# Rework of the layer-1 modulation sums and of the second output-weight split inside layer 0's output projection

A Trainium2 kernel in Tile, reviewed for correctness before it was run.

## The reference

~~~python
import jax, jax.numpy as jnp
from jax import lax
import numpy as np
D_MODEL = 1024
BATCH = 1
SEQ = 512
DEPTH = 2
GRID_W = 64
CTX_LEN = 256
N_Q_HEADS = 8
N_KV_HEADS = 2
HEAD_DIM = 64
ATTN_WIDTH = N_Q_HEADS * HEAD_DIM
KV_WIDTH = N_KV_HEADS * HEAD_DIM
Q_BLOCK = 128
ROPE_THETA = 10000.0
POOL_WINDOWS = (2, 4, 8, 16)
N_POOL_GROUPS = 4
POOL_GROUP_DIM = 128
POOL_WIDTH = N_POOL_GROUPS * POOL_GROUP_DIM
MIX_IN_WIDTH = ATTN_WIDTH + 2 * KV_WIDTH + POOL_WIDTH
MIX_OUT_WIDTH = ATTN_WIDTH + POOL_WIDTH
CONV_WIDTH = D_MODEL
CONV_K = 3
N_EXPERTS = 16
EXPERT_FF = 1024
CAPACITY_FACTOR = 2
NORM_EPS = 1e-6
DEEPNORM_ALPHA = (2 * DEPTH) ** 0.25
DEEPNORM_BETA = (8 * DEPTH) ** -0.25
kernel_name = 'hybrid_flow_trunk_gqa_pool_shortconv_ecmoe'
def _layer_norm(x, g, b):
    xf = x.astype(jnp.float32)
    mu = jnp.mean(xf, axis=-1, keepdims=True)
    xc = xf - mu
    var = jnp.mean(xc * xc, axis=-1, keepdims=True)
    y = xc * lax.rsqrt(var + NORM_EPS) * g.astype(jnp.float32) + b.astype(jnp.float32)
    return y.astype(x.dtype)
def _rms_norm(x, g):
    xf = x.astype(jnp.float32)
    y = xf * lax.rsqrt(jnp.mean(xf * xf, axis=-1, keepdims=True) + NORM_EPS)
    return (y * g.astype(jnp.float32)).astype(x.dtype)
def _modulation(cond, w, b):
    m = (cond @ w + b)[:, None, :]
    return jnp.split(m, 6, axis=-1)
def _modulate(h, shift, scale):
    return h * (1.0 + scale) + shift
def _post_norm(h, branch, g, b):
    return _layer_norm(DEEPNORM_ALPHA * h + branch, g, b)
def _axial_rope_tables(rows):
    row = jnp.broadcast_to(jnp.arange(rows, dtype=jnp.float32)[:, None], (rows, GRID_W)).reshape(-1)
    col = jnp.broadcast_to(jnp.arange(GRID_W, dtype=jnp.float32)[None, :], (rows, GRID_W)).reshape(-1)
    axis_dim = HEAD_DIM // 2
    inv_freq = ROPE_THETA ** (-jnp.arange(0, axis_dim, 2, dtype=jnp.float32) / axis_dim)
    ang = jnp.concatenate([row[:, None] * inv_freq, col[:, None] * inv_freq], axis=-1)
    return jnp.cos(ang), jnp.sin(ang)
def _apply_rope(x, cos, sin):
    xf = x.astype(jnp.float32).reshape(x.shape[:-1] + (HEAD_DIM // 2, 2))
    x0, x1 = xf[..., 0], xf[..., 1]
    c = cos[None, :, None, :]
    s = sin[None, :, None, :]
    out = jnp.stack([x0 * c - x1 * s, x0 * s + x1 * c], axis=-1).reshape(x.shape)
    return out.astype(x.dtype)
def _blocked_attention(q, k, v):
    b, lq = q.shape[:2]
    grp = N_Q_HEADS // N_KV_HEADS
    nb = lq // Q_BLOCK
    qb = q.reshape(b, nb, Q_BLOCK, N_KV_HEADS, grp, HEAD_DIM).transpose(1, 0, 2, 3, 4, 5)
    scale = HEAD_DIM ** -0.5
    def one_block(qi):
        s = jnp.einsum('bqhgd,bkhd->bhgqk', qi, k, preferred_element_type=jnp.float32) * scale
        p = jax.nn.softmax(s, axis=-1)
        return jnp.einsum('bhgqk,bkhd->bqhgd', p.astype(v.dtype), v)
    o = lax.map(one_block, qb)
    return o.transpose(1, 0, 2, 3, 4, 5).reshape(b, lq, ATTN_WIDTH)
def _pool_branch(p, w_grp, p_scale):
    b, l, _ = p.shape
    pf = p.astype(jnp.float32)
    cs = jnp.concatenate([jnp.zeros((b, 1, POOL_WIDTH), jnp.float32), jnp.cumsum(pf, axis=1)], axis=1)
    t = jnp.arange(l)
    means = []
    for g, w in enumerate(POOL_WINDOWS):
        lo = jnp.maximum(t - w // 2, 0)
        hi = jnp.minimum(t + w // 2, l)
        seg = cs[:, :, g * POOL_GROUP_DIM:(g + 1) * POOL_GROUP_DIM]
        cnt = (hi - lo).astype(jnp.float32)[None, :, None]
        means.append((seg[:, hi] - seg[:, lo]) / cnt)
    pooled = (jnp.concatenate(means, axis=-1) - pf).astype(p.dtype)
    pooled = pooled.reshape(b, l, N_POOL_GROUPS, POOL_GROUP_DIM)
    out = jnp.einsum('blgc,gcd->blgd', pooled, w_grp).reshape(b, l, POOL_WIDTH)
    return out * p_scale
def _split_mix_in(h):
    return jnp.split(h, [ATTN_WIDTH, ATTN_WIDTH + KV_WIDTH, ATTN_WIDTH + 2 * KV_WIDTH], axis=-1)
def _attn_pool_mixer(u_lat, u_ctx, cos, sin, w_in, q_g, k_g, w_grp, p_scale, w_out, ctx_out):
    b, s, _ = u_lat.shape
    lc = u_ctx.shape[1]
    q, k, v, p = _split_mix_in(u_lat @ w_in)
    q = _apply_rope(_rms_norm(q.reshape(b, s, N_Q_HEADS, HEAD_DIM), q_g), cos, sin)
    k = _apply_rope(_rms_norm(k.reshape(b, s, N_KV_HEADS, HEAD_DIM), k_g), cos, sin)
    v = v.reshape(b, s, N_KV_HEADS, HEAD_DIM)
    if ctx_out:
        qc, kc, vc, pc = _split_mix_in(u_ctx @ w_in)
    else:
        kc, vc = jnp.split(u_ctx @ w_in[:, ATTN_WIDTH:ATTN_WIDTH + 2 * KV_WIDTH], 2, axis=-1)
    kc = _rms_norm(kc.reshape(b, lc, N_KV_HEADS, HEAD_DIM), k_g)
    vc = vc.reshape(b, lc, N_KV_HEADS, HEAD_DIM)
    k_all = jnp.concatenate([kc, k], axis=1)
    v_all = jnp.concatenate([vc, v], axis=1)
    a_lat = _blocked_attention(q, k_all, v_all)
    y_lat = jnp.concatenate([a_lat, _pool_branch(p, w_grp, p_scale)], axis=-1) @ w_out
    y_ctx = None
    if ctx_out:
        qc = _rms_norm(qc.reshape(b, lc, N_Q_HEADS, HEAD_DIM), q_g)
        a_ctx = _blocked_attention(qc, kc, vc)
        y_ctx = jnp.concatenate([a_ctx, _pool_branch(pc, w_grp, p_scale)], axis=-1) @ w_out
    return y_lat, y_ctx
def _short_conv_mixer(u, w_in, conv_w, w_out):
    b_gate, c_gate, x_in = jnp.split(u @ w_in, 3, axis=-1)
    z = lax.conv_general_dilated(c_gate * x_in, conv_w[:, None, :], window_strides=(1,),
                                 padding=((CONV_K // 2, CONV_K // 2),),
                                 dimension_numbers=('NWC', 'WIO', 'NWC'),
                                 feature_group_count=CONV_WIDTH)
    return (b_gate * z) @ w_out
def _expert_choice_ffn(u, w_router, w_g, w_u, w_d):
    b, n, _ = u.shape
    cap = CAPACITY_FACTOR * n // N_EXPERTS
    logits = jnp.einsum('bnd,de->ben', u, w_router, preferred_element_type=jnp.float32)
    aff = jax.nn.softmax(logits, axis=1)
    gate, idx = lax.top_k(aff, cap)
    bidx = jnp.arange(b)[:, None, None]
    xe = u[bidx, idx]
    hg = jnp.einsum('becd,edf->becf', xe, w_g)
    hu = jnp.einsum('becd,edf->becf', xe, w_u)
    ye = jnp.einsum('becf,efd->becd', jax.nn.silu(hg) * hu, w_d) * gate[..., None].astype(u.dtype)
    return jnp.zeros_like(u).at[bidx, idx].add(ye)
def setup_inputs(seed: int = 0) -> dict:
    key = jax.random.key(seed)
    ks = jax.random.split(key, 24)
    f32 = jnp.float32
    n_even = (DEPTH + 1) // 2
    n_odd = DEPTH // 2
    def dense(k, shape, fan_in, mult=1.0):
        return jax.random.normal(k, shape, f32) * (mult * fan_in ** -0.5)
    def gain(k, shape):
        return 1.0 + 0.02 * jax.random.normal(k, shape, f32)
    def small(k, shape):
        return 0.02 * jax.random.normal(k, shape, f32)
    return {
        'x': jax.random.normal(ks[0], (BATCH, SEQ, D_MODEL), f32),
        'c': jax.random.normal(ks[1], (BATCH, D_MODEL), f32),
        'ctx': jax.random.normal(ks[2], (BATCH, CTX_LEN, D_MODEL), f32),
        'c_ctx': jax.random.normal(ks[3], (D_MODEL,), f32),
        'w_mod': dense(ks[4], (DEPTH, D_MODEL, 6 * D_MODEL), D_MODEL, 0.5),
        'b_mod': 0.01 * jax.random.normal(ks[5], (DEPTH, 6 * D_MODEL), f32),
        'ln_mix_g': gain(ks[6], (DEPTH, D_MODEL)),
        'ln_mix_b': small(ks[7], (DEPTH, D_MODEL)),
        'ln_ffn_g': gain(ks[8], (DEPTH, D_MODEL)),
        'ln_ffn_b': small(ks[9], (DEPTH, D_MODEL)),
        'w_mix_in': dense(ks[10], (n_even, D_MODEL, MIX_IN_WIDTH), D_MODEL),
        'q_norm_g': gain(ks[11], (n_even, HEAD_DIM)),
        'k_norm_g': gain(ks[12], (n_even, HEAD_DIM)),
        'w_pool_grp': dense(ks[13], (n_even, N_POOL_GROUPS, POOL_GROUP_DIM, POOL_GROUP_DIM), POOL_GROUP_DIM),
        'pool_scale': gain(ks[14], (n_even, POOL_WIDTH)),
        'w_mix_out': dense(ks[15], (n_even, MIX_OUT_WIDTH, D_MODEL), MIX_OUT_WIDTH, DEEPNORM_BETA),
        'w_conv_in': dense(ks[16], (n_odd, D_MODEL, 3 * CONV_WIDTH), D_MODEL),
        'conv_w': dense(ks[17], (n_odd, CONV_K, CONV_WIDTH), CONV_K),
        'w_conv_out': dense(ks[18], (n_odd, CONV_WIDTH, D_MODEL), CONV_WIDTH, DEEPNORM_BETA),
        'w_router': dense(ks[19], (DEPTH, D_MODEL, N_EXPERTS), D_MODEL),
        'w_exp_gate': dense(ks[20], (DEPTH, N_EXPERTS, D_MODEL, EXPERT_FF), D_MODEL),
        'w_exp_up': dense(ks[21], (DEPTH, N_EXPERTS, D_MODEL, EXPERT_FF), D_MODEL),
        'w_exp_down': dense(ks[22], (DEPTH, N_EXPERTS, EXPERT_FF, D_MODEL), EXPERT_FF, DEEPNORM_BETA),
    }
def reference(x, c, ctx, c_ctx, w_mod, b_mod, ln_mix_g, ln_mix_b, ln_ffn_g, ln_ffn_b,
              w_mix_in, q_norm_g, k_norm_g, w_pool_grp, pool_scale, w_mix_out,
              w_conv_in, conv_w, w_conv_out,
              w_router, w_exp_gate, w_exp_up, w_exp_down):
    rows = x.shape[1] // GRID_W
    cos, sin = _axial_rope_tables(rows)
    cond_lat = jax.nn.silu(c)
    cond_ctx = jax.nn.silu(c_ctx)[None, :]
    h_lat, h_ctx = x, ctx
    for layer in range(DEPTH):
        is_even = layer % 2 == 0
        ctx_out = any(j % 2 == 0 for j in range(layer + 1, DEPTH))
        ctx_in = is_even or ctx_out
        m_lat = _modulation(cond_lat, w_mod[layer], b_mod[layer])
        u_lat = _modulate(h_lat, m_lat[0], m_lat[1])
        u_ctx = None
        if ctx_in:
            m_ctx = _modulation(cond_ctx, w_mod[layer], b_mod[layer])
            u_ctx = _modulate(h_ctx, m_ctx[0], m_ctx[1])
        if is_even:
            e = layer // 2
            y_lat, y_ctx = _attn_pool_mixer(u_lat, u_ctx, cos, sin, w_mix_in[e], q_norm_g[e], k_norm_g[e],
                                            w_pool_grp[e], pool_scale[e], w_mix_out[e], ctx_out)
        else:
            o = layer // 2
            y_lat = _short_conv_mixer(u_lat, w_conv_in[o], conv_w[o], w_conv_out[o])
            y_ctx = _short_conv_mixer(u_ctx, w_conv_in[o], conv_w[o], w_conv_out[o]) if ctx_out else None
        h_lat = _post_norm(h_lat, m_lat[2] * y_lat, ln_mix_g[layer], ln_mix_b[layer])
        f_lat = _expert_choice_ffn(_modulate(h_lat, m_lat[3], m_lat[4]), w_router[layer],
                                   w_exp_gate[layer], w_exp_up[layer], w_exp_down[layer])
        h_lat = _post_norm(h_lat, m_lat[5] * f_lat, ln_ffn_g[layer], ln_ffn_b[layer])
        if ctx_out:
            h_ctx = _post_norm(h_ctx, m_ctx[2] * y_ctx, ln_mix_g[layer], ln_mix_b[layer])
            f_ctx = _expert_choice_ffn(_modulate(h_ctx, m_ctx[3], m_ctx[4]), w_router[layer],
                                       w_exp_gate[layer], w_exp_up[layer], w_exp_down[layer])
            h_ctx = _post_norm(h_ctx, m_ctx[5] * f_ctx, ln_ffn_g[layer], ln_ffn_b[layer])
    return h_lat
_drawn_inputs = setup_inputs
def setup_inputs(seed=0):
    import zlib
    import numpy as np
    out = dict(_drawn_inputs(seed))
    spreads = {}
    factors = {'ctx': 8.0,
     'c_ctx': 7.531,
     'b_mod': 8.0,
     'q_norm_g': 8.0,
     'k_norm_g': 8.0,
     'pool_scale': 8.0}
    for name, (base, spread) in spreads.items():
        noise = np.random.default_rng([zlib.crc32(name.encode()), seed]).standard_normal(out[name].shape)
        drawn = base * np.exp(spread * noise) if base else spread * noise
        out[name] = __import__('jax').numpy.asarray(drawn.astype(out[name].dtype))
    for name, factor in factors.items():
        out[name] = (out[name] * factor).astype(out[name].dtype)
    return out
~~~

## The kernel before

This version passed the check below.

Parts that the change does not touch are left out, as marked.

~~~python
from contextlib import ExitStack
import numpy as np
import concourse.bass as bass
import concourse.tile as tile
from concourse import mybir
F32 = mybir.dt.float32
F32R = mybir.dt.float32r
BF16 = mybir.dt.bfloat16
AF = mybir.ActivationFunctionType
ALU = mybir.AluOpType
AX = mybir.AxisListType
PSUM = bass.MemoryType.PSUM
P = 128
D = 1024
KO = D // P
S = 512
TT = S // P
C = 256
NH = 8
NKV = 2
HD = 64
KH = KO // 2
KEYS = S + C
KT = KEYS // P
NE = 16
CAP = 64
EPS = 1e-6
ALPHA = (2 * 2) ** 0.25
WIN = (2, 4, 8, 16)
NEG = -1.0
BIG = 3.0e38
PAD = 8
PW = S + 2 * PAD
_C = {}
# ... lines 35 to 40 left out
NCONST = _const_layout()
NROPE, NSELB, NINV = 2 * TT * HD, P, 4 * 16
# ... lines 43 to 70 left out
_V = {}
# ... lines 72 to 78 left out
NVEC = _vec_layout()
# ... lines 80 to 136 left out
SHARED = (11,)
TN = dict(
# ... lines 139 to 146 left out
class Trunk:
# ... lines 148 to 158 left out
    def block(self, b, dt=F32, n=4096):
        self.n += 1
        return (self.x8 if b in (8, 9) else self.base).tile([P, n], dt, tag=f"B{b}" if isinstance(b, int) else b, name=f"blk{b}_{self.n}", bufs=1)
    def load(self, b, src, n, parts=1):
# ... lines 163 to 166 left out
        return t
    def next_load(self, b):
        if b in (8, 9) and not any(it and it[0][:2] == f"d{self.layer}" for it in self.queue):
            if b == 8:
# ... lines 171 to 185 left out
    def rows(self):
        return self.base.tile([P, 512], F32, name="rows", tag="rows")
    def split(self, hi, lo, src, eng=None):
        nc = self.nc
        nc.scalar.copy(hi, src)
        (eng or nc.vector).tensor_tensor(lo, src, hi.bitcast(F32), ALU.subtract)
    def mm3(self, out, ah, al, bh, bl, start, stop):
        mm = self.nc.tensor.matmul
# ... lines 194 to 196 left out
    def rsqrt(self, r, v, pool):
        nc = self.nc
        n = list(v.shape)
        t = pool.tile(n, F32, name="rs_t", tag="rs_t", bufs=2)
# ... lines 201 to 212 left out
    def ln_row(self, i, dst, scale):
        nc = self.nc
        sel = self.pick[:, 8 * i:8 * i + 8]
        for h in range(2):
            p_b = self.bank(name="p_gb")
            for j in range(4):
                q = 4 * h + j
                nc.tensor.matmul(p_b[:, j * P:j * P + P], sel[:, q:q + 1].to_broadcast([P, P]),
                                 self.lnr, start=True, stop=True)
            nc.scalar.activation(dst[h], p_b, AF.Copy, scale=scale)
    def residual(self, tt, gb):
# ... lines 224 to 229 left out
    def bank(self, tag="sc", shape=(P, 512), name="p"):
        return self.ps.tile(list(shape), F32, tag=tag, name=f"{name}_{tag}", bufs=4 if tag == "sc" else 1)
    def busy(self, n, first=False):
# ... lines 233 to 235 left out
        for _ in range(n):
            self.nc.tensor.matmul(self.idle, c.to_broadcast([P, P]), c.to_broadcast([P, 512]), start=True, stop=True)
    def mod_a(self, W, R, rows):
        nc = self.nc
        W = W.rearrange("p (k n) -> p k n", k=KO)
# ... lines 241 to 244 left out
    def mod_cols(self, layer, g, j, rows, pc, dst, sel):
        nc = self.nc
        for b in range(4):
            nc.tensor.matmul(pc[:, 2 * b:2 * b + 2], rows[:, b * P:(b + 1) * P], sel,
                             start=True, stop=True)
        bias = self.vv("bcol").rearrange("p (l i k) -> p l i k", l=2, i=6)[:, layer, 3 * g:3 * g + 2, 2 * j:2 * j + 2]
        p4 = pc[:, 0:8].rearrange("p (t k s) -> p s t k", t=2, k=2)
        for s in range(dst.shape[1]):
            nc.vector.tensor_tensor(dst[:, s, :, 2 * j:2 * j + 2], p4[:, s], bias, ALU.add)
    def mod_item(self, layer, i, misc, dve=False, pool=None, kp=0, bufs=2):
        nc = self.nc
        name = f"m{layer}_{i}"
        st = {}
        def first():
            W, b = self.w[name]
            st["rows"] = self.rows()
            self.mod_a(W, misc("mod_R"), st["rows"])
            self.next_load(b)
        def sums(k0, k1):
            W, b = self.w[name]
            W = W.rearrange("p (k n) -> p k n", k=KO)
            if k0 == 0:
                st["rows"] = self.rows() if kp in (0, KO) else pool.tile([P, 512], F32, name="m_acc", bufs=bufs)
            a = st["rows"]
            for k in range(k0, k1):
                c = self.cond[:, k, 0:1]
                if k < kp:
                    t = pool.tile([P, 512], F32, name="m_tmp") if k else a
                    nc.gpsimd.tensor_tensor(t, W[:, k], c.to_broadcast([P, 512]), ALU.mult)
                    if k:
                        nc.gpsimd.tensor_tensor(a, a, t, ALU.add)
                elif k == 0:
                    nc.vector.tensor_scalar(a, W[:, k], c, None, ALU.mult)
                else:
                    nc.vector.scalar_tensor_tensor(a, W[:, k], c, a, ALU.mult, ALU.add)
            if k1 == KO:
                self.next_load(b)
        def both(i):
            W, b = self.w[name]
            W = W.rearrange("p (k n) -> p k n", k=KO)
            if i:
                nc.vector.tensor_tensor(st["rows"], st["rows"], W[:, 0], ALU.add)
                self.next_load(b)
                return
            a = st["rows"] = self.rows()
            for k in range(KH):
                nc.gpsimd.tensor_tensor(W[:, k], W[:, k], self.cond[:, k, 0:1].to_broadcast([P, 512]), ALU.mult)
# ... lines 292 to 298 left out
        def share(i):
            W, b = self.w[name]
            W = W.rearrange("p (k n) -> p k n", k=KO)
            if i == 0:
                st["rows"] = pool.tile([P, 512], F32, name="m_acc", bufs=bufs)
            a = st["rows"]
            if i == KH:
                nc.vector.tensor_tensor(a, a, W[:, 0], ALU.add)
                self.next_load(b)
                return
            nc.gpsimd.tensor_tensor(W[:, i], W[:, i], self.cond[:, i, 0:1].to_broadcast([P, 512]), ALU.mult)
# ... lines 310 to 316 left out
        def second():
            rows = st["rows"]
            g, j = divmod(i, 6)
            if j < 4:
                m = self.mlat[:, g]
                self.mod_cols(layer, g, j, rows, misc("mod_pc"), m[:, None],
                              one.to_broadcast([P, 2]) if dve else self.vv("sel2"))
                if j == 3:
                    self.fold(self.FG if g else self.NG, m, 2 * layer if g else 1)
                return
            hf = j - 4
            p_b = misc("mod_b")
            sel = one.to_broadcast([P, P]) if dve else self.selb
            if g == 0:
                nc.tensor.matmul(p_b, sel, rows, start=True, stop=True)
                sl = self.m2b[:, hf * 512:(hf + 1) * 512]
                nc.vector.tensor_tensor(sl, p_b, sl, ALU.add)
            else:
                r = slice(64 * hf, 64 * hf + 64)
                nc.tensor.matmul(p_b[r, :], sel[:, 0:64], rows, start=True, stop=True)
                nc.vector.tensor_tensor(self.m5b[r, :], p_b[r, :], self.m5b[r, :], ALU.add)
        if dve and kp and pool is None:
            return lambda: both(0), lambda: both(1), second
        if kp < 0:
            return [lambda i=i: share(i) for i in range(KH + 1)] + [second]
        return (lambda: sums(0, kp or KH), lambda: sums(kp or KH, KO), second) if dve else (first, second)
    def load_gates(self, layer, m2b, eng=None):
        nc = self.nc
        b = self.ins["bmod"][layer:layer + 1]
        self.m2b = m2b
        eng = eng or nc.scalar
        eng.dma_start(m2b, b[:, 2 * D:3 * D].broadcast_to([P, D]))
        for hf in range(2):
# ... lines 350 to 359 left out
    def run(self):
        nc, tc, ctx, ins = self.nc, self.tc, self.ctx, self.ins
        self.base = base = ctx.enter_context(tc.tile_pool(name="base", bufs=1))
        self.cst = base.tile([P, NCONST], F32, name="cst")
        self.vec = base.tile([P, NVEC], F32, name="vec")
        nc.sync.dma_start(self.vec, ins["vec"])
        self.cond = base.tile([P, KO, 2], F32, name="cond")
        self.identb = base.tile([P, NE], BF16, name="identb")
        self.mlat = base.tile([P, 2, 2, KO], F32, name="mlat")
        self.FG = base.tile([P, 2, KO], F32, name="FG")
        self.NG = base.tile([P, 2, KO], F32, name="NG")
        self.m5b = base.tile([P, 512], F32, name="m5b")
        self.slotT = base.tile([P, TT, NE], F32, name="slotT")
        self.gates = base.tile([P, TT, 32], F32, name="gates")
        self.gateT = self.gates[:, :, 0:NE]
        nc.gpsimd.memset(self.gates, 0.0)
        self.smc = base.tile([P, 4], F32, name="smc")
        self.slotb = base.tile([P, S], BF16, name="slotb")
        nc.gpsimd.memset(self.slotb, 0.0)
        self.lnr = base.tile([P, P], F32R, name="lnr")
        self.pick = base.tile([P, 64], F32R, name="pick")
# ... lines 381 to 403 left out
    def layer0_mixer(self):
        nc, tc, ins, base = self.nc, self.tc, self.ins, self.base
        ident = self.cv("ident")
        with ExitStack() as st:
            pool = st.enter_context(tc.tile_pool(name="l0", bufs=1))
            ps = st.enter_context(tc.tile_pool(name="l0ps", bufs=1, space=PSUM))
            bk = lambda tag, name, n=512, bufs=1: ps.tile([P, n], F32, tag=tag, name=name, bufs=bufs)
            misc = lambda name: bk("misc", name)
            wgrp = pool.tile([P, 4, P], F32, name="wgrp")
            cst0 = pool.tile([P, NROPE + NSELB + NINV], F32, name="cst0")
            self.selb = cst0[:, NROPE:NROPE + NSELB]
            self.pinv = cst0[:, NROPE + NSELB:].rearrange("p (g i) -> p g i", g=4)
            condp = self.condp = pool.tile([P, KO, 32], F32, name="condp")
            nc.gpsimd.memset(condp, 0.0)
            nc.vector.tensor_copy(condp[:, :, 0:2], self.cond)
            identr = pool.tile([P, P], F32R, name="identr")
            ones = pool.tile([P, 1], F32, name="ones")
            zero = pool.tile([P, 1], F32, name="zero")
            mc = pool.tile([P, 2, 2, KO], F32, name="mc")
            kH = pool.tile([P, NKV, KEYS], F32R, name="kH")
            kL = pool.tile([98, NKV, KEYS], F32R, name="kL")
            v = pool.tile([P, KT, NKV * HD], F32, name="v")
            ms = [pool.tile([P, TT, P], F32R, name=f"ms{i}") for i in range(2)]
            junk = pool.tile([P, KEYS], BF16, name="junk")
            nmx = pool.tile([P, NH, TT], F32, name="nmx")
            sm = pool.tile([P, NH, TT], F32, name="sm")
            ri = pool.tile([P, NH, TT], F32, name="ri")
            with ExitStack() as s2:
                qp = s2.enter_context(tc.tile_pool(name="l0q", bufs=1))
                gq = qp.tile([P, 2 * HD], F32, name="gq")
                khl = qp.tile([P, 2 * KT, P], F32R, name="khl")
                ssk, rk, tk = (qp.tile([P, 2 * KT], F32, name=f"k_{i}") for i in range(3))
                ssq, rq, tq = (qp.tile([P, TT, NH], F32, name=f"q_{i}") for i in range(3))
# ... lines 437 to 462 left out
                lraw = pool.tile([64, P], F32, name="lraw")
# ... lines 464 to 481 left out
                uc = base.tile([P, KO, 2, C], F32R, tag="A", name="uc")
                wr = base.tile([P, 2, 2, 768], F32R, tag="H", name="wring")
                def mod0(p):
                    rows = self.rows()
                    self.mod_a(wm[p], misc("mod_R"), rows)
                    return rows
                def mod0_cols(p, rows):
                    self.mod_cols(0, 0, p, rows, misc("mod_pc"), mc, self.vv("sel2"))
                    sc = mc[:, :, 1, 2 * p:2 * p + 2]
                    nc.vector.tensor_scalar(sc, sc, 1.0, None, ALU.add)
# ... lines 492 to 561 left out
                qs = base.tile([P, NH, S], F32R, tag="A", name="qs")
                x = base.tile([P, TT, D], F32, tag="H", name="H")
# ... lines 564 to 601 left out
                split_wp(7, nc.gpsimd)
                self.next_load(0)
                v_copy(1)
                v_copy(2)
# ... lines 606 to 631 left out
                def k_trans():
# ... lines 633 to 635 left out
                    for m in range(2 * KT):
                        nc.tensor.matmul(pts[m // 4][:, m // 2 % 2, m % 2], khl[:, m], identr, start=True, stop=True)
                    for i, pt in enumerate(pts):
                        d = lambda a: a[:, :, 2 * i * P:(2 * i + 2) * P].rearrange("p h (t c) -> p t h c", t=2)
# ... lines 640 to 643 left out
                def q_trans(t, tag="o"):
                    sl = slice(t * P, (t + 1) * P)
                    for g in range(2):
                        pt = (misc("qtr") if g else bk(tag, "qtr", bufs=1 + (tag == "T"))).rearrange("p (h c) -> p h c", h=4)
                        for i in range(4):
                            nc.tensor.matmul(pt[:, i], qhl[:, t % 2, 4 * g + i], identr, start=True, stop=True)
                        if g:
                            nc.scalar.copy(qs[:, 4 * g:4 * g + 4, sl], pt)
# ... lines 652 to 654 left out
                def s_tile(h, t):
# ... lines 656 to 658 left out
                    for a, b in ((0, 512), (512, KEYS)):
                        nc.tensor.matmul(p[:, a:b], qs[:, h, sl], kH[:, kv, a:b], start=True, stop=False)
                        nc.tensor.matmul(p[:, a:b], qs[0:96, h, sl], kL[0:96, kv, a:b], start=False, stop=True)
                    nc.vector.tensor_reduce(nmx[:, h, t:t + 1], p, AX.X, ALU.max, negate=True)
                    nc.scalar.activation(junk, p, AF.Exp, bias=nmx[:, h, t:t + 1], accum_out=sm[:, h, t:t + 1])
                pair = lambda a, t: a[:, t:t + 2].rearrange("p t h -> p (t h)")
# ... lines 665 to 668 left out
                def mod_steps(turn, wk=None):
                    how = {"F": (True, wk, -1, 1), "K": (True, wk, 4, 1), "D": (True, None, 0, 1)}
                    for m in TN['order']:
                        for s, at in enumerate(TN['step'][m]):
                            if at == turn:
                                if s == 0:
                                    items[m] = self.mod_item(0, m, misc, *how.get(TN['kind'].get(m), ()))
                                items[m][s]()
                pb_mm(0)
# ... lines 678 to 701 left out
                s_row(0)
                self.next_load(4)
                mod_steps(-7)
                pb_mm(2, 4, KO)
                pb_out(2)
                mod_steps(-6)
                q_trans(2)
                s_row(1)
                mod_steps(-5)
                q_trans(3)
                mod_steps(-4)
                s_row(2)
                mod_steps(-3)
            self.attention(pool, ps, identr, kH, kL, v, pp, wgrp, qs, qm, ms, nmx, sm, ri, s_tile, pb_mm, pb_out, mod_steps)
        self.ps = self.ctx.enter_context(tc.tile_pool(name="sums", bufs=1, space=PSUM))
        self.open_x8(0)
        with tc.tile_pool(name="l0m", bufs=1) as wk:
            self.mix_out(0, self.apH, self.apL, self.wmix, self.other_half, self.b6, wk, [(1, 0, 4), (1, 1, 4), (1, 2, 4), (1, 3, 8)],
                         ((0, 4), (2, 1, 7), (6,)))
    def open_x8(self, layer):
        self.layer, self.spare, self.x8s = layer, None, ExitStack()
        self.x8 = self.x8s.enter_context(self.tc.tile_pool(name=f"x8_{layer}", bufs=1))
        self.next_load(8)
        self.next_load(9)
    def x_load(self):
        self.H = self.base.tile([P, TT, D], F32, tag="H", name="H")
        self.nc.scalar.dma_start(self.H, self.ins["x"])
    def attention(self, pool, ps, identr, kH, kL, v, pp, wgrp, qs, qm, ms, nmx, sm, ri, s_tile, pb_mm, pb_out, mod_steps):
        nc, tc, ins, base = self.nc, self.tc, self.ins, self.base
        ident = self.cv("ident")
        bk = lambda tag, name, n=512, bufs=1: ps.tile([P, n], F32, tag=tag, name=name, bufs=bufs)
        misc = lambda name: bk("misc", name)
        hx = self.H.rearrange("p t d -> p (t d)")
        wa, wb = (hx[:, (4 + i) * PW:(5 + i) * PW] for i in range(2))
        pd = hx[:, 6 * PW:6 * PW + S]
        self.wmix = [[], []]
        def w_tiles(h, blocks):
            t = [base.tile([P, KO, 512], F32R, tag=b, name=f"wmo{h}{b}") for b in blocks]
            self.wmix[h] = [(t[0][:, k], t[1][:, k]) for k in range(KO)]
        with tc.tile_pool(name="l0a", bufs=1) as wk:
            def m_prep(h):
# ... lines 743 to 747 left out
            def m_rows(h):
                m = ms[h % 2]
                p_m = misc("p_m")
                for t in range(TT):
                    nc.tensor.matmul(p_m[:, t * P:(t + 1) * P], m[:, t, :], identr, start=True, stop=True)
                nc.vector.tensor_copy(qm[96:98, (h // 2) % 2, h % 2], p_m[96:98])
            def pool_group(g):
# ... lines 755 to 771 left out
            def pool_mm(g):
                pg = misc("p_g")
                nc.tensor.matmul(pg, wgrp[:, g], pd, start=True, stop=True)
                pT = wk.tile([P, 512], F32, name="pT")
                nc.scalar.activation(pT, pg, AF.Copy, scale=self.vv("pscale")[:, g:g + 1])
                self.split(apH[:, 4 + g], apL[:, 4 + g], pT)
            def norm(i, osb, rb):
                h2 = slice(2 * i, 2 * i + 2)
                nc.vector.reciprocal(ri[:, h2], sm[:, h2])
                rb = rb.rearrange("p (t h d) -> p t h d", t=TT, h=2)
                (nc.gpsimd if i < 3 else nc.vector).tensor_copy(
                    rb, ri[:, h2].rearrange("p h t -> p t h")[:, :, :, None].to_broadcast([P, TT, 2, HD]))
                def fin(bank=misc):
                    p_r = bank("p_r")
                    for t in range(TT):
                        nc.tensor.transpose(p_r[:, t * P:(t + 1) * P], rb[:, t].rearrange("p h d -> p (h d)"), ident)
                    nc.vector.tensor_tensor(osb, osb, p_r, ALU.mult)
                    self.split(apH[:, i], apL[:, i], osb)
                return fin
            def pv(i, kt, p_o, pts):
# ... lines 792 to 795 left out
            def end_pair(i, p_o):
                osb = wk.tile([P, 512], F32, name="osb") if i < 3 else ptv[:, 5]
                rb = wk.tile([P, TT * P], F32, name="rb") if i < 3 else self.rows()
# ... lines 799 to 806 left out
            mod_steps(-1)
            self.b6 = b6 = self.block(6)
            ptv = b6[:, 0:3072].rearrange("p (b n) -> p b n", b=6)
            apL = self.apL = self.block(7, F32R).rearrange("p (k n) -> p k n", k=KO)
            apH = self.apH = self.block(1, F32R).rearrange("p (k n) -> p k n", k=KO)
            wmo = [self.load(b, self.item("", ins["wmo"][h])[1], 4096).rearrange("p (k n) -> p k n", k=KO)
                   for h, b in ((0, 3), (1, 5))]
            self.load_gates(0, b6[:, 3072:4096], nc.sync)
            late = []
            m_rows(0)
            m_rows(1)
            lag = fin = None
            for i in range(4):
# ... lines 820 to 822 left out
                for kt in range(KT):
# ... lines 824 to 828 left out
                    for a in range(2):
                        p_t = bk("T", "p_t", bufs=2)
                        nc.tensor.matmul(p_t, kH[:, kv, sl], qs[:, 2 * i + a], start=True, stop=False)
                        nc.tensor.matmul(p_t, kL[0:98, kv, sl], qm[0:98, i % 2, a], start=False, stop=True)
                        pt = ptv[:, (2 * kt + a) % 6]
                        nc.scalar.activation(pt, p_t, AF.Exp)
# ... lines 835 to 857 left out
                    mod_steps(turn, wk)
                    if fin:
                        late.insert(0, fin)
                        fin = None
                    if i == 3:
                        if kt == 0:
                            w_tiles(0, ("B0", "B4"))
                        for k in ((0, 1), (2,), (3,), (4, 5), (6,), (7,))[kt]:
                            self.split(*self.wmix[0][k], wmo[0][:, k])
                p_prev = p_o
            self.next_load(3)
            pv(*lag[:2], p_prev, lag[2])
            while late:
                late.pop(0)()
            self.last_pair = end_pair(3, p_prev)
        def other_half():
            w_tiles(1, ("A", "B2"))
            for k in range(KO):
                self.split(*self.wmix[1][k], wmo[1][:, k])
            self.next_load(5)
        self.other_half = other_half
    def mix_out(self, layer, aH, aL, w, others, sp, wk, mods, free):
        nc, tc = self.nc, self.tc
        H, m2b, FG = self.H, self.m2b, self.FG
        Y = H if layer == 0 else self.A
        wr = self.vv("wr").rearrange("p (l k e) -> p l k e", l=2, k=KO)[:, layer]
        misc = lambda name: self.bank(name=name)
        mods = [self.mod_item(l, i, misc, True, wk, kp) for l, i, kp in mods]
        tmp = [sp[:, i * 512:i * 512 + 512] for i in range(2)]
        us = [sp[:, (2 + i) * 512:(3 + i) * 512].rearrange("p (k n) -> p k n", k=KH) for i in range(3)]
        wgp = wk.tile([P, KO, 32], F32, name="wg")
        wg = wgp[:, :, 0:NE]
        sel = wk.tile([P, NE], F32, name="sel4")
        cc = wk.tile([P, 2, NE], F32, name="cc")
        lg = wk.tile([P, 2, NE], F32, name="lg")
        lt0, lt1 = sp[:, 2560:3072].rearrange("p (t n) -> p t n", t=TT), wk.tile([P, P], F32, name="lt1")
        one = wk.tile([P, 1], F32, name="one1")
        st = wk.tile([P, TT, 4, 6], F32, name="o_st")
        mvs = wk.tile([P, TT, 2], F32, name="o_mv")
        rr = wk.tile([P, TT, 3], F32, name="o_r")
        rt = wk.tile([P, TT, 1], F32, name="o_rt")
        nc.gpsimd.memset(one, 1.0)
        nc.gpsimd.memset(wgp, 0.0)
        nc.vector.tensor_reduce(sel, self.cv("ident").rearrange("p (c e) -> p e c", c=4)[:, 0:NE], AX.X, ALU.add)
        ws = wk.tile([P, 2, NE], F32, name="ws")
# ... lines 903 to 906 left out
        def consts():
            pc = misc("p_cc")[:, 0:2 * NE].rearrange("p (a e) -> p a e", a=2)
            nc.tensor.matmul(pc, one.to_broadcast([P, P]), ws, start=True, stop=True)
            nc.vector.tensor_scalar(cc[:, 0], pc[:, 0], -1.0, None, ALU.mult)
            nc.vector.tensor_copy(cc[:, 1], pc[:, 1])
        def project(t, n0, n1, mid=()):
# ... lines 913 to 916 left out
            for j, k in enumerate(ks):
                if layer == 0 and t + n0 == 0 and k == 3:
                    self.last_pair(misc)
                wh, wl = (v[:, n0 - o:n1 - o] for v in w[n0 // 512][k])
                self.mm3(p_y, aH[:, k, sl], aL[:, k, sl], wh, wl, j == 0, j == KO - 1)
# ... lines 922 to 925 left out
        def evac(t, n0, n1, p_y):
# ... lines 927 to 932 left out
            for q in range(n0 // 256, n1 // 256):
                nc.vector.bn_stats(st[:, t, q], Y[:, t, q * 256:q * 256 + 256])
        def norm_a(t):
            mv, r = mvs[:, t], rr[:, t]
            nc.vector.bn_aggr(mv, st[:, t])
            nc.vector.tensor_scalar(r[:, 0:1], mv[:, 1:2], EPS, None, ALU.add)
            nc.scalar.activation(rt[:, t], r[:, 0:1], AF.Ln)
# ... lines 940 to 955 left out
        def logits(t, h):
            for c in range(KH):
                nc.tensor.matmul(p_ls[t % 2][32 * c:32 * c + 32], wgp[:, KH * h + c], ut[h, t][:, c], start=True, stop=True)
            nc.scalar.copy(lt1 if h else lt0[:, t], p_ls[t % 2])
        def finals(t):
            p_f[t] = self.bank(shape=(P, NE), name="p_f")
            for h, p in enumerate((lt0[:, t], lt1)):
                nc.tensor.matmul(p_f[t], p, sel, start=h == 0, stop=h == 1)
        def softmax(t):
            g, r, l = self.gateT[:, t], rr[:, t], lg[:, t % 2]
            nm, sm = self.smc[:, 2 * (t % 2):2 * (t % 2) + 1], self.smc[:, 2 * (t % 2) + 1:2 * (t % 2) + 2]
            nc.vector.scalar_tensor_tensor(l, cc[:, 0], mvs[:, t, 0:1], p_f[t], ALU.mult, ALU.add)
            nc.vector.scalar_tensor_tensor(l, l, r[:, 1:2], cc[:, 1], ALU.mult, ALU.add)
            nc.vector.tensor_reduce(nm, l, AX.X, ALU.max, negate=True)
            nc.scalar.activation(g, l, AF.Exp, bias=nm, accum_out=sm)
            def rest():
                nc.vector.reciprocal(sm, sm)
                nc.vector.tensor_scalar(g, g, sm, None, ALU.mult)
            return rest
        def turn(t):
            nc.tensor.transpose(p_a[:, t * 64:t * 64 + P], self.gates[:, t:t + 2].rearrange("p t e -> p (t e)"),
                                self.cv("ident"))
        plan = [[(0, 0)], [(0, 1)], [(1, 0)], [(0, 2)], [(1, 1), (2, 0)], [(1, 2), (2, 1)], [(2, 2), (3, 0)], []]
        def step(q):
            for i, s in plan[q] if mods else ():
                mods[i][s]()
        def resid(n=1):
            for _ in range(min(n, len(self.resid))):
                self.resid.pop(0)()
        resid(2)
        for t in range(TT):
            p_y = project(t, 0, 512)
            if t == 0:
                consts()
                p_ls = [self.bank(q, (P, P), "p_l") for q in "gu"]
                p_f = [None] * TT
                p_a = self.bank("d", (64, 2 * P), "p_a")
            else:
                trans(t - 1, 0, 4)
            if t > 1:
                logits(t - 2, 0)
            evac(t, 0, 512, p_y)
            resid()
            if t == 0:
                others()
            step(t)
        for b in free[0]:
            self.next_load(b)
        for t in range(TT):
            lt = t == TT - 1
            for n0, n1 in ((512, 768), (768, 1024)) if lt else ((512, 1024),):
                p_y = project(t, n0, n1, (lambda: finals(1), lambda: logits(2, 1), lambda: trans(3, 4, 6)) if n0 > 512 else ())
                if n0 == 512:
                    if t == 0:
                        trans(3, 0, 4)
                        logits(2, 0)
                    else:
                        if lt:
                            finals(0)
                        trans(t - 1, 4, 8)
# ... lines 1016 to 1032 left out
        for b in free[1]:
            self.next_load(b)
        turn(0)
        finals(t)
        self.busy(8, True)
        rest = softmax(2)
        norm_b(t)
# ... lines 1040 to 1044 left out
        self.routing = (layer, p_a, sp, free[2])
        self.late = mods[3][2] if mods else None
    def topk(self, layer, aff, sp, free, steps):
        nc, tc = self.nc, self.tc
# ... lines 1049 to 1093 left out
        for b in free:
            self.next_load(b)
    def moe(self, layer):
        nc, tc, ins = self.nc, self.tc, self.ins
        last = layer == 1
        H = self.H
        if layer == 0:
            self.A = self.base.tile([P, TT, D], F32, tag="A", name="A")
        A = self.A
        with tc.tile_pool(name=f"ex{layer}", bufs=2) as wk:
            side = lambda v: [v[:, 0:512], v[:, 512:1024]]
            one = lambda name: wk.tile([P, 512], F32, name=name, bufs=1)
            g0 = side(wk.tile([P, D], F32, name="gb0", tag="yp", bufs=1)), [one("st"), one("hT")]
# ... lines 1107 to 1110 left out
            def sel_build(g, e0=0, e1=2):
                if e0 == 0:
                    sels[g] = wk.tile([P, TT, 2, CAP], F32, name="sel", bufs=1)
# ... lines 1114 to 1119 left out
            def gather(g, j0, j1, e0=0, e1=2, tag="sc"):
                n = (e1 - e0) * CAP
                if j0 % KH == 0:
                    xes[g].append(wk.tile([P, KH, 2, CAP], F32, name="xe", bufs=3))
# ... lines 1124 to 1137 left out
            def product(tag, lhs, name, between=None, by_halves=False):
                o = self.bank(tag)
                for h in range(2):
# ... lines 1141 to 1143 left out
                    W = W.rearrange("p (k n) -> p k n", k=KH)
# ... lines 1145 to 1151 left out
                    if not by_halves:
                        self.next_load(b)
                return o
            def scatter_sel(e):
                pb = self.bank("tr", name="p_sb")
                nc.tensor.matmul(pb, self.identb[:, e:e + 1].to_broadcast([P, P]), self.slotb, start=True, stop=True)
                st = wk.tile([P, S], F32R, name="st", bufs=1)
                nc.vector.tensor_scalar(st, pb, self.cv("slot1"), None, ALU.is_equal)
                return st
            def split_y(p_d, yp, m5):
                n = yp.shape[2]
                ye = self.rows()[:, 0:n]
                nc.vector.tensor_tensor(ye, p_d, m5, ALU.mult)
                for hf in range(2):
                    r, q = slice(64 * hf, 64 * hf + 64), slice(64 - 64 * hf, 128 - 64 * hf)
                    nc.scalar.copy(yp[r, hf], ye[r])
                    nc.vector.tensor_tensor(yp[q, hf], ye[r], yp[r, hf].bitcast(F32), ALU.subtract)
            def scatter(e, st, yp, t):
                pp = [self.bank(name="p_sc") for _ in range(2)]
                for hf in range(2):
                    nc.tensor.matmul(pp[hf], st[:, t * P:(t + 1) * P], yp[:, hf], start=True, stop=True)
                for hf in range(2):
                    a = A[:, t, hf * 512:hf * 512 + 512]
# ... lines 1175 to 1181 left out
            for e in range(NE):
# ... lines 1183 to 1188 left out
                sg = wk.tile([P, 512], F32, name="sg", bufs=1)
# ... lines 1190 to 1207 left out
                hT = wk.tile([P, 4, P], F32, name="hT", bufs=1)
                nc.vector.tensor_copy(hT, p_t)
                if e < NE - 1:
                    scatters(2)
                st = scatter_sel(e)
                if last and self.spare and not gb:
                    gb += [self.spare[:, v * D:v * D + D] for v in range(2)]
# ... lines 1215 to 1218 left out
                yp = wk.tile([P, 2, 512], F32R, name="yp", bufs=1)
                if e < NE - 1:
                    split_y(product("d", lhs, f"d{layer}_{e}"), yp, self.m5b)
                    prev = (e, st, yp)
            nc.scalar.preload_act_table_set("natural_log_exp_and_others")
            m5 = wk.tile([P, 2, 256], F32, name="m5c", tag="sel", bufs=1)
# ... lines 1225 to 1229 left out
            def out_mm(c, k0, k1):
                W, b = self.w[f"d{layer}_{e}_{c}"]
                W = W.rearrange("p (k n) -> p k n", k=KO)
# ... lines 1233 to 1239 left out
            def early_sum(t, c):
                a = A[:, t, c * 512:c * 512 + 512]
                y = wk.tile([P, 512], F32, name="l_y", tag="xe", bufs=3)
                nc.scalar.activation(y, sum_mm(t, c), AF.Copy, scale=self.gateT[:, t, e:e + 1])
                nc.gpsimd.tensor_tensor(a, a, y, ALU.add)
            def sum_mm(t, c):
                pp = self.bank(name="p_sc")
                for q in range(2):
                    nc.tensor.matmul(pp[:, q * 256:q * 256 + 256], st[:, t * P:(t + 1) * P], yps[:, c, q],
                                     start=True, stop=True)
                return pp
            def last_sum(t, c, sums=None):
# ... lines 1252 to 1255 left out
            hs = wk.tile([P, TT, 2], F32, name="l_hs", bufs=1)
            nm = wk.tile([P, TT, 1], F32, name="l_nm", bufs=1)
            r = wk.tile([P, TT, 3], F32, name="l_r", bufs=1)
            bst = wk.tile([P, TT, 2, 6], F32, name="l_st", bufs=1)
# ... lines 1260 to 1274 left out
            def square(t):
                junk = wk.tile([P, D], BF16, name="junk", tag="sg", bufs=1)
# ... lines 1277 to 1291 left out
            for t in range(2 - last, TT):
                if last:
                    junk = wk.tile([P, D], BF16, name="junk", tag="sg", bufs=1)[:, 0:512]
# ... lines 1295 to 1344 left out
            else:
# ... lines 1346 to 1371 left out
                self.rs.append(self.prep_conv(2))
                self.next_load(self.w["ci0"][1])
                for g in range(4):
                    self.post1(1, g, wk)
                    if g == 1:
                        self.rs.append(self.prep_conv(3, nc.gpsimd))
    def post1(self, b, g, wk):
        nc = self.nc
        sl = slice(b * 256, b * 256 + 256)
        u = wk.tile([P, 2, 256], F32, name="u1t", tag="xe", bufs=3)
# ... lines 1382 to 1406 left out
    def layer1_mixer(self):
        nc, tc, ins, base = self.nc, self.tc, self.ins, self.base
        uH, uL = self.u1
        with tc.tile_pool(name="l1", bufs=1) as pool:
            gH = pool.tile([P, KO, S], F32R, name="gH")
            gL = pool.tile([P, KO, S], F32R, name="gL")
            rx, ry = self.rblk
            hx = base.tile([P, TT, D], F32, tag="A", name="A")
            self.H, self.A = hx, self.H
            gb = [[pool.tile([P, 512], F32, name=f"l1gb{v}{h}") for h in range(2)] for v in range(2)]
# ... lines 1417 to 1426 left out
            cw = self.vv("convw").rearrange("p (j w) -> p j w", w=3)
            misc = lambda name: self.bank(name=name)
            rs = self.rs
            wo = []
            wraw = lambda h: self.w[f"wco{h}"][0].rearrange("p (k n) -> p k n", k=KO)
            def out_rows(i):
                r = self.ring[(i // 2) % 2][:, i % 2].rearrange("p s k c -> p s (k c)")
                for q in range(2):
                    n = slice(q * 512, q * 512 + 512)
                    wo.append((r[:, 0, n], r[:, 1, n]))
                    self.split(*wo[-1], wraw(0)[:, len(wo) - 1])
            steps = [s for i in range(4, 12) for s in self.mod_item(1, i, misc, True, kp=KH if i in SHARED else 0)]
            for f in range(KO):
                cb, zb = cbs[f % 2], zbs[f % 2]
# ... lines 1441 to 1459 left out
                        nc.vector.tensor_scalar(zb, tb[:, 0:S], cw[:, f, 0:1], None, ALU.mult)
                        for w in (1, 2):
                            nc.vector.scalar_tensor_tensor(zb, tb[:, w:w + S], cw[:, f, w:w + 1], zb,
                                                           ALU.mult, ALU.add)
                    else:
                        nc.vector.tensor_tensor(zb, zb, p_b, ALU.mult)
                        self.split(gH[:, f], gL[:, f], zb)
                if f < KO - 2:
                    self.next_load(self.w[f"ci{f + 1}"][1])
            bt = self.w[f"ci{KO - 1}"][1]
            while steps:
                steps.pop(0)()
            out_rows(3 * KO - 1)
            w = [wo, []]
            self.next_load(self.w["wco0"][1])
            def other_half():
                wu = [self.block(q, F32R).rearrange("p (k n) -> p k n", k=KO) for q in self.ublk]
                w[1] += [(wu[0][:, k], wu[1][:, k]) for k in range(KO)]
                for k in range(KO):
                    self.split(*w[1][k], wraw(1)[:, k])
                self.next_load(self.w["wco1"][1])
            self.mix_out(1, gH, gL, w, other_half, self.block(bt), pool, [],
                         (self.rblk, self.ublk, (bt,)))
_OUT = "out"
def kernel(**inputs):
    import concourse.bacc as bacc
    from concourse.bass_utils import run_bass_kernel_spmd
    arrays = _pack(inputs)
    nc = bacc.Bacc("TRN2", target_bir_lowering=False, num_devices=1, dynamic_dma_scratch_size=256)
    ins = {k: nc.dram_tensor(k, v.shape, mybir.dt.from_np(v.dtype), kind="ExternalInput").ap()
           for k, v in arrays.items()}
    out = nc.dram_tensor(_OUT, (P, TT, D), F32, kind="ExternalOutput").ap()
# ... lines 1492 to 1498 left out
~~~

## The change

The layer-1 modulation row sums that run under layer 0's output projection move off GpSimd and entirely onto VectorE. They are cut into half-sums and re-spaced over the projection's eight steps. The first three items accumulate in the step's work pool. The fourth, which finishes after that pool closes, uses the long-lived row buffer. The hi/lo split of the second half of the output weights is spread over the first two token tiles, so that evacuations are not queued behind eight splits.

~~~diff
--- before.py
+++ after.py
@@ -263,9 +263,9 @@
         def sums(k0, k1):
             W, b = self.w[name]
             W = W.rearrange("p (k n) -> p k n", k=KO)
             if k0 == 0:
-                st["rows"] = self.rows() if kp in (0, KO) else pool.tile([P, 512], F32, name="m_acc", bufs=bufs)
+                st["rows"] = self.rows() if pool is None or kp == KO else pool.tile([P, 512], F32, name="m_acc", bufs=bufs)
             a = st["rows"]
             for k in range(k0, k1):
                 c = self.cond[:, k, 0:1]
                 if k < kp:
@@ -715,9 +715,9 @@
             self.attention(pool, ps, identr, kH, kL, v, pp, wgrp, qs, qm, ms, nmx, sm, ri, s_tile, pb_mm, pb_out, mod_steps)
         self.ps = self.ctx.enter_context(tc.tile_pool(name="sums", bufs=1, space=PSUM))
         self.open_x8(0)
         with tc.tile_pool(name="l0m", bufs=1) as wk:
-            self.mix_out(0, self.apH, self.apL, self.wmix, self.other_half, self.b6, wk, [(1, 0, 4), (1, 1, 4), (1, 2, 4), (1, 3, 8)],
+            self.mix_out(0, self.apH, self.apL, self.wmix, self.other_half, self.b6, wk, [(1, 0, wk), (1, 1, wk), (1, 2, wk), (1, 3, None)],
                          ((0, 4), (2, 1, 7), (6,)))
     def open_x8(self, layer):
         self.layer, self.spare, self.x8s = layer, None, ExitStack()
         self.x8 = self.x8s.enter_context(self.tc.tile_pool(name=f"x8_{layer}", bufs=1))
@@ -869,21 +869,23 @@
             pv(*lag[:2], p_prev, lag[2])
             while late:
                 late.pop(0)()
             self.last_pair = end_pair(3, p_prev)
-        def other_half():
-            w_tiles(1, ("A", "B2"))
-            for k in range(KO):
+        def other_half(t):
+            if t == 0:
+                w_tiles(1, ("A", "B2"))
+            for k in range(4 * t, 4 * t + 4) if t < 2 else ():
                 self.split(*self.wmix[1][k], wmo[1][:, k])
-            self.next_load(5)
+            if t == 1:
+                self.next_load(5)
         self.other_half = other_half
     def mix_out(self, layer, aH, aL, w, others, sp, wk, mods, free):
         nc, tc = self.nc, self.tc
         H, m2b, FG = self.H, self.m2b, self.FG
         Y = H if layer == 0 else self.A
         wr = self.vv("wr").rearrange("p (l k e) -> p l k e", l=2, k=KO)[:, layer]
         misc = lambda name: self.bank(name=name)
-        mods = [self.mod_item(l, i, misc, True, wk, kp) for l, i, kp in mods]
+        mods = [self.mod_item(l, i, misc, True, pl) for l, i, pl in mods]
         tmp = [sp[:, i * 512:i * 512 + 512] for i in range(2)]
         us = [sp[:, (2 + i) * 512:(3 + i) * 512].rearrange("p (k n) -> p k n", k=KH) for i in range(3)]
         wgp = wk.tile([P, KO, 32], F32, name="wg")
         wg = wgp[:, :, 0:NE]
@@ -974,9 +976,9 @@
             return rest
         def turn(t):
             nc.tensor.transpose(p_a[:, t * 64:t * 64 + P], self.gates[:, t:t + 2].rearrange("p t e -> p (t e)"),
                                 self.cv("ident"))
-        plan = [[(0, 0)], [(0, 1)], [(1, 0)], [(0, 2)], [(1, 1), (2, 0)], [(1, 2), (2, 1)], [(2, 2), (3, 0)], []]
+        plan = [[], [(0, 0)], [(0, 1), (1, 0)], [(0, 2), (1, 1)], [(1, 2), (2, 0)], [(2, 1), (3, 0)], [(2, 2), (3, 1)], []]
         def step(q):
             for i, s in plan[q] if mods else ():
                 mods[i][s]()
         def resid(n=1):
@@ -995,10 +997,9 @@
             if t > 1:
                 logits(t - 2, 0)
             evac(t, 0, 512, p_y)
             resid()
-            if t == 0:
-                others()
+            others(t)
             step(t)
         for b in free[0]:
             self.next_load(b)
         for t in range(TT):
@@ -1471,9 +1472,11 @@
                 steps.pop(0)()
             out_rows(3 * KO - 1)
             w = [wo, []]
             self.next_load(self.w["wco0"][1])
-            def other_half():
+            def other_half(t):
+                if t:
+                    return
                 wu = [self.block(q, F32R).rearrange("p (k n) -> p k n", k=KO) for q in self.ublk]
                 w[1] += [(wu[0][:, k], wu[1][:, k]) for k in range(KO)]
                 for k in range(KO):
                     self.split(*w[1][k], wraw(1)[:, k])
~~~

## The check

The check is the build for the chip, then a run in the instruction-level simulator with its race detector on. The run must end, and the outputs must be finite and agree with the reference within bounds. The ways it can end:

A. it passes
B. a data race: two accesses to the same memory (SBUF, PSUM or DRAM) that nothing orders, a PSUM bank conflict among them
C. a semaphore race: a wait that different increments can meet, or an increment or clear that is not ordered with a wait and can change what the wait sees
D. deadlock or hang: instructions wait on each other for ever, whether the build finds the cycle, the simulator stops, or the run times out
E. NaN or inf turns up in an output or on the way
F. wrong values: finite, but they differ from the reference by more than the check allows
G. a read of memory that was never written or still holds another tile's data, or an access out of bounds
H. the build refuses the kernel: no space, an operand or instruction that the hardware rules do not allow, or a check of the builder such as low-precision accumulation
I. the chip stops the program with an error

## The review, before the run

**Accumulator choice and lifetime.** This is the riskiest place.
- With `kp` now 0, `sums` would have taken `self.rows()` under the old test. The new test, `pool is None or kp == KO`, sends items 0–2 to `m_acc` in `wk`.
- Item 3 has `pool` None, so it uses `rows` in `base`. That is required, because `self.late = mods[3][2]` may run after `l0m` has closed.
- Other callers keep their behaviour. "D" and the unshared layer-1 items have no pool and `kp` 0, so they still get `rows`. "K" with a pool has `kp` 4, so it still gets `m_acc`. `both` and `share` are still selected by the unchanged tests on `kp` and `pool`.

**`m_acc` slots (two).**
- First writes come at step 1 (item 0), step 2 (item 1) and step 4 (item 2).
- Item 0's last reader, `(0, 2)`, is at step 3, before item 2's first write. At most two are live in code order, so there is no slot cycle.

**`rows` slot (one).**
- The previous tenant visible here is `rb` of the last head pair. Its transposes run in `self.last_pair(misc)` in the first projection.
- Item 3 takes the slot at step 5 instead of step 6 and keeps it to `late`. Only the interval between steps 5 and 6 is new, and no visible code there calls `rows()`.

**Plan completeness.**
- `mod_item` with `kp` 0 returns `sums(0, 4)`, `sums(4, 8)` and `second`.
- Items 0–2 have all three stages in order. Item 3 has `(3, 0)` at step 5, `(3, 1)` at step 6, and `second` as `late`.
- The old item 3 did everything in one stage. The new plan adds the second half, so k = 4..7 are not lost, and `next_load` fires once per item.

**Weight queue order.**
- Old calls by block: 5, m1_0's, 0, 4, m1_1's, m1_2's, m1_3's, 2, 1, 7.
- New calls by block: 5, m1_0's, m1_1's, 0, 4, m1_2's, m1_3's, 2, 1, 7.
- Loads issued before `(0,0)`, `(1,0)`, `(2,0)` and `(3,0)` are 1, 2, 5 and 6 in both versions. Every `self.w[name]` that existed before exists now.
- Among the items that these calls load, three change blocks, but consumers look the block up through `self.w`.
- If m1_1 sits in block 8 or 9, that block moves earlier in the rotation. It then drains earlier at the layer's end, which suits the guard in `next_load`. The body of `next_load` is not shown, so this deserves the least trust.

**`other_half`.**
- `w_tiles(1, ("A", "B2"))` runs only at t = 0. Splits cover k 0..3 at t = 0 and 4..7 at t = 1. For t = 2 and 3 the conditional range is `()`.
- `self.next_load(5)` follows the last read of `wmo[1]`.
- `w[1]` is first used in the second projection loop, after both halves. `w` is the same list object as `self.wmix`, so the replaced entry is seen.
- Layer 1's version returns for nonzero t, so its `next_load` still runs once. Its `mods` is empty, so the tuple change does not matter.

**Engines and ordering.** The sums are ordinary tile reads and writes on VectorE, and Tile orders them against the DMA, the later matmul and the block reload. No manual semaphore is touched.

**PSUM.** `mod_pc` still takes one "sc" bank and is read immediately by `mod_cols`. Only `(1, 2)` moves, one step earlier, and it holds nothing across steps.

**Space.** `m_tmp` disappears from `l0m`, while `m_acc` keeps two buffers. SBUF demand in that pool falls.

**Numerics and uninitialised reads.** k = 0 writes the accumulator with `tensor_scalar`, and k = 1..7 add with `scalar_tensor_tensor`. The order is the same as before and in fp32, and layer 1 already uses this path. The pointer scalar `self.cond[:, k, 0:1]` is unchanged.

Chances: A 90%, B 1%, C 0.5%, D 3%, E 0.5%, F 2%, G 1.5%, H 1%, I 0.5%.
Forecast: A

## The result

The version passed the check. It also gave the right result on a Trainium2 chip.

## An earlier try

An earlier version of this change deadlocked:

~~~text
DeadlockException: Deadlock detected!
Tile blk0_132_4519 (needed by I-4675, InstTensorCopy from kernel.py::190) is waiting for a slot of tag 'B0' of pool 'base' (bufs=1); all of that tag's slots are held by blk0_131_4518.
Tile blk5_135_4874 (needed by I-4875, InstDMACopy from kernel.py::166) is waiting for a slot of tag 'B5' of pool 'base' (bufs=1); all of that tag's slots are held by blk5_129_4372.
If the tiles on a line above must be live at the same time, raise bufs= for their tag or give some of them another tag.
  line 1495, in kernel: with tile.TileContext(nc) as tc:
~~~

From that version to this one:

~~~diff
--- before.py
+++ after.py
@@ -258,19 +258,19 @@
         def first():
             W, b = self.w[name]
             st["rows"] = self.rows()
             self.mod_a(W, misc("mod_R"), st["rows"])
             self.next_load(b)
         def sums(k0, k1):
             W, b = self.w[name]
             W = W.rearrange("p (k n) -> p k n", k=KO)
             if k0 == 0:
-                st["rows"] = self.rows() if pool is None else pool.tile([P, 512], F32, name="m_acc", bufs=bufs)
+                st["rows"] = self.rows() if pool is None or kp == KO else pool.tile([P, 512], F32, name="m_acc", bufs=bufs)
             a = st["rows"]
             for k in range(k0, k1):
                 c = self.cond[:, k, 0:1]
                 if k < kp:
                     t = pool.tile([P, 512], F32, name="m_tmp") if k else a
                     nc.gpsimd.tensor_tensor(t, W[:, k], c.to_broadcast([P, 512]), ALU.mult)
                     if k:
                         nc.gpsimd.tensor_tensor(a, a, t, ALU.add)
                 elif k == 0:
@@ -867,21 +867,21 @@
                 p_prev = p_o
             self.next_load(3)
             pv(*lag[:2], p_prev, lag[2])
             while late:
                 late.pop(0)()
             self.last_pair = end_pair(3, p_prev)
         def other_half(t):
             if t == 0:
                 w_tiles(1, ("A", "B2"))
-            for k in range(2 * t, 2 * t + 2):
+            for k in range(4 * t, 4 * t + 4) if t < 2 else ():
                 self.split(*self.wmix[1][k], wmo[1][:, k])
-            if t == TT - 1:
+            if t == 1:
                 self.next_load(5)
         self.other_half = other_half
     def mix_out(self, layer, aH, aL, w, others, sp, wk, mods, free):
         nc, tc = self.nc, self.tc
         H, m2b, FG = self.H, self.m2b, self.FG
         Y = H if layer == 0 else self.A
         wr = self.vv("wr").rearrange("p (l k e) -> p l k e", l=2, k=KO)[:, layer]
         misc = lambda name: self.bank(name=name)
         mods = [self.mod_item(l, i, misc, True, pl) for l, i, pl in mods]
@@ -971,19 +971,19 @@
             nc.vector.tensor_reduce(nm, l, AX.X, ALU.max, negate=True)
             nc.scalar.activation(g, l, AF.Exp, bias=nm, accum_out=sm)
             def rest():
                 nc.vector.reciprocal(sm, sm)
                 nc.vector.tensor_scalar(g, g, sm, None, ALU.mult)
             return rest
         def turn(t):
             nc.tensor.transpose(p_a[:, t * 64:t * 64 + P], self.gates[:, t:t + 2].rearrange("p t e -> p (t e)"),
                                 self.cv("ident"))
-        plan = [[(0, 0)], [(0, 1)], [(1, 0)], [(0, 2)], [(1, 1), (2, 0)], [(1, 2), (2, 1)], [(2, 2), (3, 0)], []]
+        plan = [[], [(0, 0)], [(0, 1), (1, 0)], [(0, 2), (1, 1)], [(1, 2), (2, 0)], [(2, 1), (3, 0)], [(2, 2), (3, 1)], []]
         def step(q):
             for i, s in plan[q] if mods else ():
                 mods[i][s]()
         def resid(n=1):
             for _ in range(min(n, len(self.resid))):
                 self.resid.pop(0)()
         resid(2)
         for t in range(TT):
             p_y = project(t, 0, 512)
~~~

## Which parts matter

Each of these was run through the same check:

- the change without its part at lines 267 to 267 (from `st["rows"] = self.rows() if kp in (0, KO) else pool.tile([P, 512], F32`) of the kernel before: passed the check

## Why

**Load rotation.** This is the fragile part. `self.next_load(b)` takes a block, and from the printed code the next weight appears to go into whichever block calls. Its body is not fully printed.
- The version before calls for block 5, m1_0's, 0, 4, m1_1's, m1_2's, m1_3's, then 2, 1, 7.
- This version calls for block 5, m1_0's, m1_1's, 0, 4, m1_2's, m1_3's, then 2, 1, 7.
- There are ten calls in each. They differ only in moving m1_1's call ahead of 0 and 4.

**The earlier try.** It broke this sequence in two ways.
- It had `if t == TT - 1:` in front of `self.next_load(5)`, while its plan ran `(0, 1)` at step 1. So m1_0's block called before block 5.
- Its plan stopped at `(2, 2), (3, 0)`. With `kp` 0 an item returns `sums(0, 4)`, `sums(4, 8)` and `second`. Without `(3, 1)`, item 3 never ran with `k1` equal to `KO`, so m1_3's block never called. Nine calls remained, so by this reading every later weight moved one place along.

**Its deadlock.** By tile numbers, code order is `blk5_129`, `blk0_131`, `blk0_132`, `blk5_135`.
- On B0 the holder `blk0_131` comes before the waiter `blk0_132`, whose first writer is the copy in `split` at line 190.
- On B5 the holder `blk5_129` comes before the waiter `blk5_135`, which is filled by a DMA from `load`.
- In each pair the later tile waits for the earlier one. The message does not list the readers that keep the holders alive.
- The waiting B0 tile is named `blk…`, so it comes from `block`. The destinations of layer 0's `other_half` come from `w_tiles` and are named `wmo…`. The stuck split is therefore elsewhere, which fits a rotation that went wrong and surfaced later.

**What repaired it.** `if t == 1:` puts block 5's call ahead of m1_0's again. `(3, 1)` at step 6 restores m1_3's call. Both repairs came in one step, so the runs do not say which one was needed. The added `or kp == KO` changes nothing for the callers shown, since none of them has `kp` equal to `KO`.

**Values of item 3.** By reading, leaving out `(3, 1)` would also have lost k = 4..7 from that row sum. That was not run to an output, because the build stopped first.

**Accumulators.** With line 267 put back, `kp` 0 sends all four items to `self.rows()`, a tag with one slot. That version passed. Item 1's first write at step 2 then stands before item 0's last read at step 3 in the code. The likely reason it still builds is that `(0, 2)` needs nothing from item 1, so the reads can go ahead while the write waits. The new line is thus not needed to pass the check; separate `m_acc` tiles let the items overlap.

**Second weight half.** Splits for k 0..3 run at t = 0 and k 4..7 at t = 1. `self.next_load(5)` follows the last read of `wmo[1]`. The second projection loop is the first user of `w[1]`. A call for block 5 ahead of the last split is not run.

**Numerics.** k = 0 writes the accumulator with `tensor_scalar`. The later k add in fp32 with `scalar_tensor_tensor`, in the old order.

## On a chip

The chip run gave the right result, so nothing stays open for that run. One dependence that matters on silicon is the chain of VectorE accumulations on `a`: the Trainium skill's VectorE page says a same-engine read after write is not safe on silicon without a wait. Here that wait is left to the semaphores that Tile generates; the printed code has none of its own.

## The review in hindsight

The forecast was right, and two steps decided it. One was listing the block order of `next_load` calls in both versions. The other was the sentence "The new plan adds the second half, so k = 4..7 are not lost, and `next_load` fires once per item." The earlier try lacked that stage, had the block-5 call out of place, and deadlocked over block slots. Placing the least trust in the rotation was well judged.

One real flaw is the ranking. The review opened with the accumulator choice as "the riskiest place", but the version without line 267 passed. Its slot argument for `m_acc` was right, but the condition it used, last read before the next first write in code order, is not a necessary one. With line 267 put back, one slot served although item 1's first write stands before `(0, 2)`, which depends on nothing of item 1.

## What to carry to other kernels

When a work item is cut into stages or moved, list the sequence of buffer-release and load calls before and after, and compare both its length and its order. A missing or displaced call can show up as a deadlock over slots that is reported at lines the change never touched. For a tag with one slot, ask whether the holder's last read depends on the waiter, directly or through other waits; a first write that merely stands earlier in the code did not block the build here.
